# A change to a kernel

A Trainium2 kernel in raw Bass. Each change is traced through the code before it is run; then its result is given, and at the end why.

## The inputs

From the reference program:

~~~python
D_MODEL = 1024
BATCH = 1
SEQ = 512
DEPTH = 1
F32 = jnp.float32
EPS = 1e-6
MEM_LEN = 256
GRID_W = 64
CONV_W = 3
ML_HEADS = 4
ML_HEAD_DIM = 128
ML_WIDTH = ML_HEADS * ML_HEAD_DIM
ML_CHUNK = 64
NA_HEADS = 8
NA_HEAD_DIM = 64
NA_WIDTH = NA_HEADS * NA_HEAD_DIM
NA_WIN_ROWS_MAX = 8
NA_WIN_COLS = 16
XA_HEADS = 4
XA_HEAD_DIM = 128
XA_WIDTH = XA_HEADS * XA_HEAD_DIM
N_BRANCHES = 3
D_FF = 2816
IN_SPLITS = (ML_WIDTH, ML_WIDTH, ML_WIDTH, ML_WIDTH, 4 * ML_HEADS, 3 * NA_WIDTH, XA_WIDTH, N_BRANCHES * D_MODEL)
IN_WIDTH = sum(IN_SPLITS)
NEG_INIT = -1e30
DEPTH_2 = 2
N_A = DEPTH_2 // 2
N_B = DEPTH_2 - N_A
N_HEADS = 16
HEAD_DIM = D_MODEL // N_HEADS
Q_BLOCK = 128
_drawn_inputs = setup_inputs
def setup_inputs(seed=0):
    out = dict(first_inputs(seed))
    for name, value in second_inputs(seed + 1).items():
        if name != "x":
            out[name + "_2"] = value
    return out
def setup_inputs(seed=0):
    import zlib
    import numpy as np
    out = dict(_drawn_inputs(seed))
    spreads = {}
    factors = {'b_ml_igate': 8.0,
     'b_ml_conv': 7.156,
     'ml_norm_g': 2.826,
     'na_rpb': 5.397,
     'mem_norm_g': 8.0,
     'b_merge_gate': 8.0,
     'b_ffn_conv': 4.186,
     'attn_norm_2': 3.394,
     'ffn_norm_2': 5.395,
     'kv_norm_2': 28.728,
     'k_norm_2': 32.707,
     'q_norm_2': 27.253}
    for name, (base, spread) in spreads.items():
        noise = np.random.default_rng([zlib.crc32(name.encode()), seed]).standard_normal(out[name].shape)
        drawn = base * np.exp(spread * noise) if base else spread * noise
        out[name] = __import__('jax').numpy.asarray(drawn.astype(out[name].dtype))
    for name, factor in factors.items():
        out[name] = (out[name] * factor).astype(out[name].dtype)
    return out
~~~

## The kernel

This version passes the check below. Parts that the changes do not touch are left out, as marked.

~~~python
import numpy as np
import concourse.bass as bass
from concourse import mybir
F32 = mybir.dt.float32
F32R = mybir.dt.float32r
ALU = mybir.AluOpType
ACT = mybir.ActivationFunctionType
AX = mybir.AxisListType
P = 128
D = 1024
KB = D // P
S = 512
TB = S // P
M = 256
MB = M // P
F = 2816
FB = F // P
NSLOT = 4
UW = KB * P
EPS = 1e-6
NEG = -1e30
ML_H, XA_H, FA_PAIRS, NA_PAIRS = 4, 4, 8, 4
GRID = 64
RPB_R, RPB_C = 15, 31
RPB_W = GRID - 16 + RPB_C + GRID - 16
DOWN_KC = (8, 7, 7)
_COLS = [("mix_g", KB), ("mem_g", KB), ("mlc0", 8), ("mlc1", 8), ("mlc2", 8), ("mlb", 8), ("mlg", 4),
# ... lines 28 to 31 left out
COL, NCOL = {}, 0
for _n, _w in _COLS:
    COL[_n] = NCOL
    NCOL += _w
SLOTS = []
# ... lines 37 to 54 left out
UNITS = [u for u, _ in SLOTS if u is not None]
UIDX = {u: n for n, u in enumerate(UNITS)}
NATT = len(UNITS)
BIAS_AFTER = {("naq", 0): 0, ("naq", 1): 1, ("naq", 3): 2, ("mlq", 0): 3}
STEPS = [s for _, s in SLOTS if s is not None and s[0] in ("xa", "na")]
SIDX = {s: n for n, s in enumerate(STEPS)}
LEV = {}
VEV = {}
EXTRA = []
# ... lines 64 to 68 left out
    if _prev is not None and _prev[0] in ("memv", "nav", "mlv", "gate"):
        _ex.append(("tr",) + _prev)
    if _st is not None and _st[0] in ("ml", "end") and _st[1] >= 1 and _st[2] == 2:
# ... lines 72 to 79 left out
U, O = {}, {}
# ... lines 81 to 83 left out
    U[_n], O[_n] = _u, _o
    _u, _o = _u + _nu, _o + _no
FA_L = 7
_o = O["fa"] + FA_L * FA_PAIRS
for _n, _nu, _no in (("bout", 8, 8), ("up2", 44, 44), ("down2", 24, 8)):
    U[_n], O[_n] = _u, _o
    _u, _o = _u + _nu, _o + _no
NUNITS = _u
SPL = {"x": 0, "mem": 8, "out": 16, "down0": 24, "aout": 32, "down1": 40, "bout": 48}
NORM = {"x": 0, "mem": 1, "out": 2, "down0": 3, "aout": 4, "down1": 5, "bout": 6}
def two_blocks(nc, A, out):
    base = (nc.sbuf_base + 63) // 64 * 64
    top = [base]
    def fixed(name, shape, dt=F32):
        t = nc.alloc_sbuf_tensor_at(name, shape, dt, offset=top[0])
        n = 4
        for d in shape[1:]:
            n *= d
        top[0] += (n + 31) // 32 * 32
        return t
    X = fixed("X", [P, KB, S])
    XH = fixed("XH", [P, KB, S], F32R)
    XL = fixed("XL", [P, KB, S], F32R)
    RAW = fixed("RAW", [P, NSLOT, UW])
    WH = fixed("WH", [P, NSLOT, UW], F32R)
    WL = fixed("WL", [P, NSLOT, UW], F32R)
    R = fixed("R", [P, S])
    RM = fixed("RM", [P, M])
    SS = fixed("SS", [P, S])
    SQ = fixed("SQ", [P, S])
    TA = fixed("TA", [P, S])
    TC = fixed("TC", [P, S])
    TD = fixed("TD", [P, S])
    TE = fixed("TE", [P, S])
    ONES = fixed("ONES", [P, P])
    BLK = fixed("BLK", [P, P])
    IDN = fixed("IDN", [P, P])
    LO = fixed("LO", [P, P])
    UP = fixed("UP", [P, P])
    PAR = fixed("PAR", [P, NCOL])
    HB = fixed("HB", [P, 24])
    UT = fixed("UT", [P, TB, 64])
    EPSC = fixed("EPSC", [P, 1])
    MX = fixed("MX", [P, 2])
    NX = fixed("NX", [P, 2])
    RS = fixed("RS", [P, 2])
    RI = fixed("RI", [P, 2])
    zone = top[0]
    assert zone + 91 * 1024 <= nc.sbuf_usable_end, (zone, nc.sbuf_usable_end)
    def at(name, kib, shape, dt=F32):
        n = 4
        for d in shape[1:]:
            n *= d
        assert kib * 1024 + n <= 91 * 1024
        return nc.alloc_sbuf_tensor_at(name, shape, dt, offset=zone + int(kib * 1024))
    NM = at("NM", 90, [P, 2, P])
    Y = at("Y", 0, [P, 12, S])
    MEMT = at("MEMT", 0, [P, KB, M])
    SX = at("SX", 24, [P, 2, S])
    PT = at("PT", 28, [P, 2, S])
    PB = at("PB", 32, [P, 3, S])
    ZERO = at("ZERO", 32, [P, M])
    GU = at("GU", 34, [64, 2, S])
    Q = at("Q", 38, [P, 2, S])
    K = at("K", 42, [P, 2, S])
    V = at("V", 46, [P, 2, TB, P])
    SO = at("SO", 50, [P, 2, S])
    XQ = at("XQ", 38, [P, 4, S])
    MK = at("MK", 46, [P, 4, M])
    MV = at("MV", 50, [P, MB, 4 * P])
    GT = at("GT", 54, [64, 4, S])
    UE = at("UE", 54, [P, ML_H, 4, S])
    MH = at("MH", 62, [P, KB, M], F32R)
    ML = at("ML", 70, [P, KB, M], F32R)
    QN = at("QN", 62, [P, 2, S])
    KN = at("KN", 66, [P, 2, S])
    VN = at("VN", 70, [P, 2, TB, P])
    BN = at("BN", 74, [P, 2, 2, 14, GRID])
    FI = at("FI", 86, [P, 2, S])
    YH = at("YH", 24, [P, 12, S], F32R)
    YL = at("YL", 48, [P, 12, S], F32R)
    GH = at("GH", 0, [P, KB, S], F32R)
    GL = at("GL", 72, [P, KB, S], F32R)
    FH = at("FH", 0, [P, FB, S], F32R)
    FL = at("FL", 44, [P, FB, S], F32R)
    AH = at("AH", 0, [P, KB, S], F32R)
    AL = at("AL", 16, [P, KB, S], F32R)
    FQ = at("FQ", 32, [P, 2, S])
    FK = at("FK", 36, [P, 2, S])
    FV = at("FV", 40, [P, 2, TB, P])
    FG = at("FG", 44, [P, 2, S])
    FX = at("FX", 48, [P, 2, S])
    FP = at("FP", 52, [P, 2, S])
    CB = at("CB", 56, [P, 2, 2, S])
    FY = at("FY", 64, [P, KB, S])
    FC = at("FC", 80, [16, 3, S])
    NMR = at("NMR", 86, [P, 2, P], F32R)
    IDR = at("IDR", 87, [P, P], F32R)
    bank = [nc.alloc_psum_tensor(f"bank{b}", [P, S], F32) for b in range(8)]
    LB = bank[0:2]
    SB = bank[2:4]
    TRB = bank[4:6]
    OB = bank[6:8]
    NB = bank[7]
    gates_d = nc.dram_tensor("gates_scratch", [2, 64, S], F32, kind="Internal").ap()
    fc_d = nc.dram_tensor("forget_scratch", [16, S], F32, kind="Internal").ap()
    sem = nc.alloc_semaphore
    raw_full = [sem(f"raw_full{s}") for s in range(NSLOT)]
    hi_ready, lo_ready, unit_done = sem("hi_ready"), sem("lo_ready"), sem("unit_done")
    lin_free = sem("lin_free")
    x_in, par_in, mem_in, consts, masks = sem("x_in"), sem("par_in"), sem("mem_in"), sem("consts"), sem("masks")
    sq_ready, split_ready = sem("sq_ready"), sem("split_ready")
    fin_arg, fin_r = sem("fin_arg"), sem("fin_r")
    norm_sum, r_ready = sem("norm_sum"), sem("r_ready")
    epi_done, half_act, v_src, v_ready = sem("epi_done"), sem("half_act"), sem("v_src"), sem("v_ready")
    extra_full = sem("extra_full")
    s_full, s_read, mx_ready, p_exp, p_ready = (sem(n) for n in ("s_full", "s_read", "mx_ready", "p_exp", "p_ready"))
    t_full, t_out, pv_done, o_free = sem("t_full"), sem("t_out"), sem("pv_done"), sem("o_free")
    bias_in = [sem("bias_in0"), sem("bias_in1")]
# ... lines 203 to 205 left out
        sem(n) for n in ("e_arg", "e_ready", "ms_full", "ms_read", "mp_ready", "mpv_done", "nd_free"))
# ... lines 207 to 210 left out
        sem(n) for n in ("conv_ready", "glu_ready", "ff_ready", "ffh_ready", "ffl_ready"))
    a_ready, ah_ready, al_ready = sem("a_ready"), sem("ah_ready"), sem("al_ready")
    fgate_dve, fgate_act, fc_out = sem("fgate_dve"), sem("fgate_act"), sem("fc_out")
    cb_in = [sem("cb_in0"), sem("cb_in1")]
    q_raw, q_sq, q_sum, q_rs, fg_ready = (sem(n) for n in ("q_raw", "q_sq", "q_sum", "q_rs", "fg_ready"))
    f_src, f_trs, f_v, f_g, f_th, f_epi = (sem(n) for n in ("f_src", "f_trs", "f_v", "f_g", "f_th", "f_epi"))
    fs_full, fs_read, fmx, fp_exp, fp_ready, ft_full, ft_out, fpv, fo_free, fy = (
        sem(n) for n in ("fs_full", "fs_read", "fmx", "fp_exp", "fp_ready", "ft_full", "ft_out", "fpv", "fo_free",
                         "fy"))
    oh_ready, ol_ready = sem("oh_ready"), sem("ol_ready")
    out_done = sem("out_done")
    def col(name, n=0, rows=slice(0, P)):
        return PAR[rows, bass.ds(COL[name] + n, 1)]
    def blk(t, n):
        return t[:, bass.ds(n, 1), :].rearrange("p o s -> p (o s)")
# ... lines 226 to 228 left out
    def _(sp):
        def load(u0, j, i, per, src, width):
            s = (u0 + j) % NSLOT
            if u0 + j >= NSLOT:
                sp.wait_ge(lo_ready, i * per + (u0 + j - NSLOT + 1))
            sp.dma_start(RAW[:, s, 0:width], src).then_inc(raw_full[s], 16)
        def stream(name, w, iters, per):
            with sp.Fori(0, iters) as i:
                for j in range(per):
                    load(U[name], j, i, per, w[bass.ds(i * per + j, 1), :, :].rearrange("o p n -> p (o n)"), UW)
        def stream_down(name, w):
            with sp.Fori(0, 2) as i:
                for j in range(12):
                    k0 = sum(DOWN_KC[:j % 3]) * P
                    kw = DOWN_KC[j % 3] * P
                    load(U[name], j, i, 12,
                         w[bass.ds(i * 4 + j // 3, 1), :, k0:k0 + kw].rearrange("o p n -> p (o n)"), kw)
# ... lines 246 to 249 left out
        for u in range(NATT):
# ... lines 251 to 259 left out
            if heads:
                sp.wait_ge(gates_out, 32)
                if heads[0] == 0:
                    sp.wait_ge(v_ready, VEV[("gate", 0)] + 1)
                else:
                    sp.wait_ge(o_free, 2 + 4)
                for h in heads:
                    for g in range(2):
                        for d in range(2):
                            row = gates_d[g, 32 * d + h, :]
                            sp.dma_start(UE[:, h, 2 * g + d, :], row.partition_broadcast(P)).then_inc(ue_in, 16)
        with sp.Fori(0, 4) as i:
            for j in range(12):
# ... lines 273 to 280 left out
        stream("ain", A["w_ain"], 6, 4)
        stream("aout", A["w_aout"], 2, 4)
        stream("up1", A["w_up1"], 11, 4)
        stream_down("down1", A["w_down1"])
        load(U["f"], 0, 0, 0, A["w_f"], UW)
        for p in range(FA_PAIRS + 1):
            if p >= 1:
                pp = p - 1
                if pp == 0:
                    sp.wait_ge(fc_out, 16)
                if pp >= 2:
                    sp.wait_ge(fs_read, 8 * (pp - 1))
                for j in range(2):
                    sp.dma_start(CB[:, pp % 2, j, :], fc_d[2 * pp + j, :].partition_broadcast(P))\
                        .then_inc(cb_in[pp % 2], 16)
            if p < FA_PAIRS:
                for j in range(4):
                    load(U["fa"], 4 * p + j, 0, 0, A["w_fa"][4 * p + j, :, :], UW)
        stream("bout", A["w_bout"], 2, 4)
        stream("up2", A["w_up2"], 11, 4)
        stream_down("down2", A["w_down2"])
        for n in range(KB):
            sp.wait_ge(lin_free, O["down2"] + n + 3)
            sp.dma_start(out[n, :, :], X[:, n, :]).then_inc(out_done, 16)
        sp.wait_ge(out_done, 16 * KB)
    @block.gpsimd
    def _(pool):
        def lo(u0, j, i, per):
            s = (u0 + j) % NSLOT
            pool.wait_ge(hi_ready, i * per + (u0 + j + 1))
            nc.gpsimd.tensor_tensor(WL[:, s, :], RAW[:, s, :], WH[:, s, :].bitcast(F32), ALU.subtract)\
                .then_inc(lo_ready, 1)
        def los(name, iters, per):
            with pool.Fori(0, iters) as i:
                for j in range(per):
                    lo(U[name], j, i, per)
        for t, v in ((ONES, 1.0), (BLK, 0.0), (IDN, 0.0), (LO, 1.0), (UP, 1.0), (NM, 0.0), (EPSC, EPS), (ZERO, 0.0)):
            nc.gpsimd.memset(t[:], v).then_inc(consts, 1)
        pool.wait_ge(consts, 8)
        nc.gpsimd.memset(BLK[0:64, 0:64], 1.0)
        pool.drain()
        nc.gpsimd.memset(BLK[64:128, 64:128], 1.0)
        pool.drain()
        nc.gpsimd.affine_select(out=IDN[:], in_=IDN[:], compare_op=ALU.not_equal, fill=1.0, base=0,
                                pattern=[[-1, P]], channel_multiplier=1)
        nc.gpsimd.affine_select(out=LO[:], in_=LO[:], compare_op=ALU.is_ge, fill=0.0, base=0,
# ... lines 327 to 329 left out
        for half in range(2):
            r = slice(64 * half, 64 * half + 64)
            pool.drain()
            nc.gpsimd.affine_select(out=NM[r], in_=NM[r], compare_op=ALU.is_ge, fill=NEG, base=0,
                                    pattern=[[-64, 2], [1, P]], channel_multiplier=-1)
        pool.drain().then_inc(masks, 1)
        for u in range(NATT):
            lo(0, u, 0, 0)
# ... lines 338 to 367 left out
    def _(act):
        A_ = nc.scalar.activation
        def hi(u0, j, i, per):
            if not isinstance(i, int) or u0 + j + i * per < NUNITS:
                s = (u0 + j) % NSLOT
                act.wait_ge(raw_full[s], i * (16 * per // NSLOT) + 16 * ((u0 + j) // NSLOT + 1))
                if u0 + j >= NSLOT:
                    act.wait_ge(unit_done, i * per + (u0 + j - NSLOT + 1))
                A_(WH[:, s, :], RAW[:, s, :], ACT.Copy).then_inc(hi_ready, 1)
        AHEAD = 3
        def split(src, n, name, g, dst, width=S):
            c = SPL[name] + n
            if not (isinstance(c, int) and c == 0):
                act.wait_ge(split_ready, c)
            A_(SQ[:, 0:width], src, ACT.Square)
            A_(dst, src, ACT.Identity, scale=g).then_inc(sq_ready, 1)
        def rstd(name, dst, width, inv):
            act.wait_ge(norm_sum, NORM[name] + 1)
            A_(SQ[:, 0:width], NB[:, 0:width], ACT.Ln, scale=inv, bias=EPSC[:, 0:1])
            act.drain()
            A_(dst, SQ[:, 0:width], ACT.Exp, scale=-0.5).then_inc(r_ready, 1)
        act.wait_ge(par_in, 16)
        act.wait_ge(x_in, 64)
        for n in range(KB):
            split(X[:, n, :], n, "x", col("mix_g", n), XH[:, n, :])
        act.wait_ge(mem_in, 16)
        for n in range(KB):
            split(MEMT[:, n, :], n, "mem", col("mem_g", n), MH[:, n, :], M)
            if n < 3:
                hi(0, n, 0, 0)
        act.wait_ge(consts, 8)
        act.wait_ge(split_ready, 16)
        rstd("x", R[:], S, 1.0 / D)
        act.drain()
        rstd("mem", RM[:], M, 1.0 / D)
        na_y = 0
        for t, (un, st) in enumerate(SLOTS):
            u = UIDX[un] if un else None
# ... lines 406 to 414 left out
            if st and st[0] == "ml":
# ... lines 416 to 418 left out
                A_(SX[:, 0, P * s:S], SX[:, 0, P * s:S], ACT.Exp, scale=-1.0)
                A_(SX[:, 1, 0:P * (s + 1)], SX[:, 1, 0:P * (s + 1)], ACT.Exp, scale=-1.0).then_inc(e_ready, 1)
            if st and st[0] in ("ml", "end") and st[1] >= 1:
                h = st[1] - 1
                if st[2] == 2:
                    act.wait_ge(h_ready, h + 1)
                    A_(SQ[:], FI[:, 0, :], ACT.Square).then_inc(h_sq, 1)
                if st[2] == 3:
                    act.wait_ge(h_sum, h + 1)
# ... lines 428 to 462 left out
        with act.Fori(0, 4) as i:
            for n in range(2):
                for b in range(3):
                    hi(U["merge"], 6 * n + b + AHEAD, i, 12)
                    act.wait_ge(mg_arg, i * 6 + (3 * n + b + 1))
                    A_(TC[:] if b == 0 else TD[:] if b == 1 else TE[:], TA[:], ACT.Tanh, scale=0.5,
                       bias=HB[:, bass.ds(i * 2 + (b * 8 + n), 1)]).then_inc(mg_act, 1)
                for b in range(3):
                    hi(U["merge"], 6 * n + 3 + b + AHEAD, i, 12)
                act.wait_ge(mrg, i * 2 + (n + 1))
                A_(blk(GH, i * 2 + n), TA[:], ACT.Copy).then_inc(mrg_hi, 1)
        def residual(name, iters, per, outs, gain, last=False):
            def body(i, at_end):
                for j in range(per):
                    if not (at_end and j + AHEAD >= per):
                        hi(U[name], j + AHEAD, i, per)
                    if (j + 1) % (per // outs) == 0:
                        n = j // (per // outs)
                        nn = i * outs + n
                        if not last:
                            act.wait_ge(lin_free, i * outs + (O[name] + n + 3))
                            act.wait_ge(split_ready, i * outs + (SPL[name] + n))
                            A_(blk(XH, nn), blk(X, nn), ACT.Identity, scale=col(gain, nn))
                            if name == "down0":
                                A_(TE[:], blk(X, nn), ACT.Square, scale=col("fin", nn))
                            A_(SQ[:], blk(X, nn), ACT.Square).then_inc(sq_ready, 1)
            if last:
                body(0, False)
                body(1, True)
            else:
                with act.Fori(0, iters) as i:
                    body(i, False)
                act.wait_ge(split_ready, SPL[name] + KB)
                rstd(name, R[:], S, 1.0 / D)
        def up(name, l, iters, fn):
            with act.Fori(0, iters) as i:
                for n in range(2):
                    hi(U[name], 2 * n + AHEAD, i, 4)
                    act.wait_ge(conv_ready, i * 2 + (FB * l + n + 1))
                    A_(TD[:], TC[:], fn).then_inc(glu_ready, 1)
                    hi(U[name], 2 * n + 1 + AHEAD, i, 4)
                    act.wait_ge(ff_ready, i * 2 + (FB * l + n + 1))
                    A_(blk(FH, i * 2 + n), TA[:], ACT.Copy).then_inc(ffh_ready, 1)
        residual("out", 2, 4, 4, "fg0")
        up("up0", 0, 11, ACT.Gelu_apprx_tanh)
        residual("down0", 2, 12, 4, "ag0")
        act.wait_ge(fin_arg, 1)
        A_(TD[:], TD[:], ACT.Ln, scale=1.0 / D, bias=EPSC[:, 0:1])
        act.drain()
        A_(TD[:], TD[:], ACT.Exp, scale=-0.5).then_inc(fin_r, 1)
        with act.Fori(0, 2) as i:
            for n in range(4):
                for r in range(3):
                    hi(U["ain"], 3 * n + r + AHEAD, i, 12)
                act.wait_ge(a_ready, i * 4 + (n + 1))
                A_(blk(AH, i * 4 + n), TA[:], ACT.Copy).then_inc(ah_ready, 1)
        residual("aout", 2, 4, 4, "fg1")
        up("up1", 1, 11, ACT.Silu)
        residual("down1", 2, 12, 4, "kvg")
        act.wait_ge(unit_done, U["f"])
        with act.Fori(0, KB) as i:
            A_(blk(AH, i), blk(X, i), ACT.Identity, scale=col("ag1", i)).then_inc(ah_ready, 1)
        hi(U["f"], AHEAD, 0, 0)
        act.wait_ge(fgate_dve, 1)
        A_(FC[:, 2, :], FC[:, 2, :], ACT.Abs)
        act.drain()
        A_(FC[:, 2, :], FC[:, 2, :], ACT.Exp, scale=-1.0)
        act.drain()
        A_(FC[:, 2, :], FC[:, 2, :], ACT.Ln, bias=ONES[0:16, 0:1]).then_inc(fgate_act, 1)
        act.wait_ge(fgate_dve, 2)
        act.dma_start(fc_d[:, :], FC[:, 1, :]).then_inc(fc_out, 16)
        act.wait_ge(masks, 1)
        A_(NMR[:], NM[:], ACT.Copy)
        A_(IDR[:], IDN[:], ACT.Copy)
        act.drain()
        def o_split(n):
            act.wait_ge(fy, n + 1)
            if n == 0:
                act.wait_ge(unit_done, U["bout"])
            A_(AH[:, n, :], FY[:, n, :], ACT.Copy).then_inc(oh_ready, 1)
        for p in range(FA_PAIRS + 1):
            for s in range(4):
# ... lines 545 to 553 left out
                if p < FA_PAIRS and s in (1, 2):
                    act.wait_ge(q_sum, 2 * p + s)
                    A_(TD[:], LB[(O["fa"] + FA_L * p + (1, 3)[s - 1]) % 2][:], ACT.Ln, scale=1.0 / 64,
                       bias=EPSC[:, 0:1])
                    act.drain()
                    A_(TD[:], TD[:], ACT.Exp, scale=-0.5).then_inc(q_rs, 1)
                if p < FA_PAIRS and s < 2:
                    act.wait_ge(q_raw, 2 * p + s + 1)
                    A_(SQ[:], TA[:], ACT.Square).then_inc(q_sq, 1)
                if p < FA_PAIRS and s == 3:
                    act.wait_ge(f_g, p + 1)
                    A_(TE[:], TC[:], ACT.Exp, scale=-1.0).then_inc(f_th, 1)
                    act.drain()
                    A_(TE[:], TE[:], ACT.Ln, bias=ONES[:, 0:1])
                    act.drain()
                    A_(FG[:, p % 2, :], TE[:], ACT.Exp, scale=-1.0).then_inc(fg_ready, 1)
                if p >= 1:
                    for j in range(2):
# ... lines 572 to 584 left out
    def _(dve):
        v = nc.vector
        def split(src, n, name, g, h, l, width=S, acc=SS):
            dve.wait_ge(sq_ready, SPL[name] + n + 1 if isinstance(n, int) else n + (SPL[name] + 1))
            v.tensor_tensor(acc[:, 0:width], acc[:, 0:width], SQ[:, 0:width], ALU.add)
            v.scalar_tensor_tensor(out=l, in0=src, scalar=g, in1=h.bitcast(F32), op0=ALU.mult,
                                   op1=ALU.subtract).then_inc(split_ready, 1)
        dve.sem_inc(lin_free, 2)
        v.memset(SS[:], 0.0)
        v.memset(TD[:, 0:M], 0.0)
        dve.wait_ge(par_in, 16)
        v.tensor_scalar(HB[:], PAR[:, COL["bmg"]:COL["bmg"] + 24], 0.5, None, ALU.mult)
        ag = PAR[:, COL["ag0"]:COL["ag0"] + KB]
        v.tensor_tensor(ag, ag, PAR[:, COL["fin"]:COL["fin"] + KB], ALU.mult)
        v.tensor_scalar(PAR[:, COL["qn"]:COL["qn"] + 1], PAR[:, COL["qn"]:COL["qn"] + 1], 0.125, None, ALU.mult)
        dve.drain()
        for n in range(KB):
            split(X[:, n, :], n, "x", col("mix_g", n), XH[:, n, :], XL[:, n, :])
            dve.drain()
        for n in range(KB):
            split(MEMT[:, n, :], n, "mem", col("mem_g", n), MH[:, n, :], ML[:, n, :], M, TD)
            dve.drain()
        dve.wait_ge(r_ready, 2)
        def read_lin(ev, out_, in1, scalar=None):
            b = LB[LEV[ev] % 2]
            if scalar is None:
                v.tensor_tensor(out_, b[:, 0:in1.shape[1]], in1, ALU.mult).then_inc(lin_free, 1)
            else:
                v.scalar_tensor_tensor(out=out_, in0=b[:, 0:in1.shape[1]], scalar=scalar, in1=in1, op0=ALU.mult,
                                       op1=ALU.mult).then_inc(lin_free, 1)
        def conv3(c, taps, n, bias, off):
            mid = 0 - off
            w = [col(x, n) for x in taps]
# ... lines 618 to 638 left out
        MC = 0.25 * 128 ** -0.5
# ... lines 640 to 813 left out
        for n in range(12):
            dve.wait_ge(yh_ready, n + 1)
            v.tensor_tensor(YL[:, n, :], Y[:, n, :], YH[:, n, :].bitcast(F32), ALU.subtract).then_inc(mrg_lo, 1)
        with dve.Fori(0, 4) as i:
            for n in range(2):
                for b in range(3):
                    j = 6 * n + b
                    dve.wait_ge(unit_done, i * 12 + (U["merge"] + j + 1))
                    v.tensor_tensor(TA[:], LB[(O["merge"] + j) % 2][:], R[:], ALU.mult).then_inc(lin_free, 1)
                    dve.drain().then_inc(mg_arg, 1)
                    dve.wait_ge(mg_act, i * 6 + (3 * n + b + 1))
                for b in range(3):
                    j = 6 * n + 3 + b
                    g = (TC, TD, TE)[b]
                    dve.wait_ge(unit_done, i * 12 + (U["merge"] + j + 1))
                    v.scalar_tensor_tensor(out=g[:], in0=g[:], scalar=1.0, in1=LB[(O["merge"] + j) % 2][:],
                                           op0=ALU.add, op1=ALU.mult).then_inc(lin_free, 1)
                    dve.drain()
                    if b == 1:
                        v.tensor_tensor(TC[:], TC[:], TD[:], ALU.add)
                v.tensor_tensor(TC[:], TC[:], TE[:], ALU.add)
                dve.drain()
                v.tensor_scalar(TA[:], TC[:], 0.5, None, ALU.mult).then_inc(mrg, 1)
                dve.wait_ge(mrg_hi, i * 2 + (n + 1))
                v.tensor_tensor(blk(GL, i * 2 + n), TA[:], blk(GH, i * 2 + n).bitcast(F32), ALU.subtract)\
                    .then_inc(mrg_lo, 1)
                dve.drain()
        def residual(name, iters, per, outs, gain, last=False):
            v.memset(SS[:], 0.0)
            if name == "down0":
                v.memset(TC[:], 0.0)
            dve.drain()
            with dve.Fori(0, iters) as i:
                for n in range(outs):
                    nn = i * outs + n
                    dve.wait_ge(unit_done, i * per + (U[name] + (n + 1) * per // outs))
                    v.tensor_tensor(blk(X, nn), blk(X, nn), LB[(O[name] + n) % 2][:], ALU.add).then_inc(lin_free, 1)
                    if not last:
                        dve.drain()
                        dve.wait_ge(sq_ready, i * outs + (SPL[name] + n + 1))
                        v.tensor_tensor(SS[:], SS[:], SQ[:], ALU.add)
                        if name == "down0":
                            v.tensor_tensor(TC[:], TC[:], TE[:], ALU.add)
                        v.scalar_tensor_tensor(out=blk(XL, nn), in0=blk(X, nn), scalar=col(gain, nn),
                                               in1=blk(XH, nn).bitcast(F32), op0=ALU.mult, op1=ALU.subtract)\
                            .then_inc(split_ready, 1)
            if not last:
                dve.wait_ge(r_ready, NORM[name] + 1)
        def up(name, l, iters, off, taps, bias):
            with dve.Fori(0, iters) as i:
                for n in range(2):
                    nn = i * 2 + n
                    dve.wait_ge(unit_done, i * 4 + (U[name] + 2 * n + 1))
                    v.tensor_tensor(TA[:], LB[0 if (O[name] % 2) == 0 else 1][:], R[:], ALU.mult)\
                        .then_inc(lin_free, 1)
                    dve.drain()
                    conv3(TA, taps, nn, bias, off).then_inc(conv_ready, 1)
                    dve.wait_ge(unit_done, i * 4 + (U[name] + 2 * n + 2))
                    v.tensor_tensor(TE[:], LB[1 if (O[name] % 2) == 0 else 0][:], R[:], ALU.mult)\
                        .then_inc(lin_free, 1)
                    dve.drain()
                    dve.wait_ge(glu_ready, i * 2 + (FB * l + n + 1))
                    v.tensor_tensor(TA[:], TE[:], TD[:], ALU.mult).then_inc(ff_ready, 1)
                    dve.wait_ge(ffh_ready, i * 2 + (FB * l + n + 1))
                    v.tensor_tensor(blk(FL, nn), TA[:], blk(FH, nn).bitcast(F32), ALU.subtract).then_inc(ffl_ready, 1)
                    dve.drain()
        residual("out", 2, 4, 4, "fg0")
        up("up0", 0, 11, -1, ("fc00", "fc01", "fc02"), "fb0")
        residual("down0", 2, 12, 4, "ag0")
        v.tensor_tensor(TD[:], R[:], R[:], ALU.mult)
        dve.drain()
        v.tensor_tensor(TD[:], TD[:], bank[6][:], ALU.mult).then_inc(fin_arg, 1)
        dve.wait_ge(fin_r, 1)
        v.tensor_tensor(SQ[:], TD[:], R[:], ALU.mult)
        dve.drain()
        with dve.Fori(0, 2) as i:
            for n in range(4):
                for r, dst in enumerate((TE, TD, TA)):
                    j = 3 * n + r
                    dve.wait_ge(unit_done, i * 12 + (U["ain"] + j + 1))
                    v.tensor_tensor(dst[:], LB[(O["ain"] + j) % 2][:], SQ[:], ALU.mult).then_inc(lin_free, 1)
                v.scalar_tensor_tensor(out=blk(X, i * 4 + n), in0=blk(X, i * 4 + n), scalar=col("fin", i * 4 + n),
                                       in1=R[:], op0=ALU.mult, op1=ALU.mult)
                dve.drain()
                v.tensor_tensor(TA[:], TA[:], TD[:], ALU.mult)
                dve.drain()
                conv3(TA, ("ac0", "ac1", "ac2"), i * 4 + n, None, -2)
                dve.drain()
                v.tensor_tensor(TA[:], TC[:], TE[:], ALU.mult).then_inc(a_ready, 1)
                dve.wait_ge(ah_ready, i * 4 + (n + 1))
                v.tensor_tensor(blk(AL, i * 4 + n), TA[:], blk(AH, i * 4 + n).bitcast(F32), ALU.subtract)\
                    .then_inc(al_ready, 1)
                dve.drain()
        residual("aout", 2, 4, 4, "fg1")
        up("up1", 1, 11, -2, ("fc10", "fc11", "fc12"), None)
        residual("down1", 2, 12, 4, "kvg")
        with dve.Fori(0, KB) as i:
            dve.wait_ge(ah_ready, i + (KB + 1))
            v.scalar_tensor_tensor(out=blk(AL, i), in0=blk(X, i), scalar=col("ag1", i), in1=blk(AH, i).bitcast(F32),
                                   op0=ALU.mult, op1=ALU.subtract).then_inc(al_ready, 1)
        dve.wait_ge(unit_done, U["f"] + 1)
        v.tensor_tensor(TA[0:16, :], LB[O["f"] % 2][0:16, :], R[0:16, :], ALU.mult).then_inc(lin_free, 1)
        dve.drain()
        v.tensor_scalar(TA[0:16, :], TA[0:16, :], col("bf", 0, slice(0, 16)), None, ALU.add)
        dve.drain()
        v.tensor_scalar(FC[:, 0, :], TA[0:16, :], 0.0, None, ALU.min)
        v.tensor_copy(FC[:, 2, :], TA[0:16, :]).then_inc(fgate_dve, 1)
        dve.wait_ge(fgate_act, 1)
        v.tensor_tensor(FC[:, 0, :], FC[:, 2, :], FC[:, 0, :], ALU.subtract)
        v.memset(TE[0:16, :], 1.0)
        dve.drain()
        v.tensor_tensor_scan(FC[:, 1, :], TE[0:16, :], FC[:, 0, :], 0.0, ALU.mult, ALU.add).then_inc(fgate_dve, 1)
        def o_split(n):
            dve.wait_ge(oh_ready, n + 1)
            v.tensor_tensor(AL[:, n, :], FY[:, n, :], AH[:, n, :].bitcast(F32), ALU.subtract).then_inc(ol_ready, 1)
        def o_gate(pp):
            dve.wait_ge(fpv, 8 * (pp + 1))
            dve.wait_ge(fg_ready, pp + 1)
            v.tensor_tensor(FY[:, pp, :], OB[0][:], FG[:, pp % 2, :], ALU.mult).then_inc(fo_free, 1)
            dve.drain().then_inc(fy, 1)
        for p in range(FA_PAIRS + 1):
            o0 = O["fa"] + FA_L * p
            for s in range(4):
                if p >= 1:
# ... lines 938 to 940 left out
                    if s == 0:
                        dve.wait_ge(cb_in[pp % 2], 32 * (pp // 2 + 1))
                    for j in range(2):
                        dve.wait_ge(fs_full, 2 * g + j + 1)
                        if g >= 1:
                            dve.wait_ge(ft_full, 2 * g + j - 1)
                        v.tensor_tensor_reduce(out=FX[:, j, 0:nk], in0=SB[j][:, 0:nk], in1=CB[:, pp % 2, j, 0:nk],
                                               scale=1.0, scalar=NEG, op0=ALU.add, op1=ALU.max,
                                               accum_out=MX[:, j:j + 1]).then_inc(fs_read, 1)
                        dve.drain()
                        v.tensor_scalar(NX[:, j:j + 1], MX[:, j:j + 1], -1.0, None, ALU.mult).then_inc(fmx, 1)
# ... lines 952 to 957 left out
                if p < FA_PAIRS:
# ... lines 959 to 965 left out
                    if s == 3:
                        dve.wait_ge(f_trs, p + 1)
                        v.tensor_copy(FV[:, p % 2, :, :], LB[(o0 + 5) % 2][:].rearrange("p (t c) -> p t c", c=P))\
                            .then_inc(lin_free, 1)
                        dve.drain().then_inc(f_v, 1)
                    dve.wait_ge(unit_done, U["fa"] + 4 * p + s + 1)
                    b = LB[(o0 + (0, 2, 4, 6)[s]) % 2]
                    if s < 2:
                        v.tensor_tensor(TA[:], b[:], R[:], ALU.mult).then_inc(lin_free, 1)
                        dve.drain().then_inc(q_raw, 1)
                    elif s == 2:
                        if p:
                            dve.wait_ge(f_th, p)
                        v.tensor_tensor(TC[:], b[:], R[:], ALU.mult).then_inc(lin_free, 1)
                        dve.drain().then_inc(f_src, 1)
                    else:
                        v.tensor_tensor(TC[:], b[:], R[:], ALU.mult).then_inc(lin_free, 1)
                        dve.drain()
                        v.tensor_scalar(TC[:], TC[:], -87.0, None, ALU.max)
# ... lines 985 to 997 left out
    def _(pe):
        mm = nc.tensor.matmul
        def unit(u0, j, i, per, kc, xh, xl, k0, dst, start=True, stop=True, width=S, ready=None, before_last=None):
            s = (u0 + j) % NSLOT
            pe.wait_ge(lo_ready, i * per + (u0 + j + 1))
            for k in range(kc):
                if before_last and k == kc - 1:
# ... lines 1005 to 1011 left out
                last = mm(dst[:, 0:width], WL[:, s, w], a, start=False, stop=stop and k == kc - 1)
            last.then_inc(unit_done, 1)
        def norm(name, src, width, total):
            pe.wait_ge(split_ready, total)
            if NORM[name]:
                pe.wait_ge(r_ready, NORM[name])
            if name == "down0":
                mm(bank[6][:], ONES[:], TC[:], start=True, stop=True)
            mm(NB[:, 0:width], ONES[:], src, start=True, stop=True).then_inc(norm_sum, 1)
        pe.wait_ge(consts, 8)
        pe.wait_ge(masks, 1)
        norm("x", SS[:], S, 16)
        norm("mem", TD[:, 0:M], M, 16)
        def need(un):
            pe.wait_ge(epi_done, UIDX[un] + 1)
# ... lines 1027 to 1141 left out
        def linear(name, iters, per, xh, xl, ready, norm_of=None, before_last=None):
            def body(i, first):
                for j in range(per):
                    pe.wait_ge(lin_free, i * per + (O[name] + j + 1))
                    if first and j == 0:
                        unit(U[name], j, i, per, KB, xh, xl, 0, LB[O[name] % 2], ready=ready,
                             before_last=before_last)
                        if norm_of:
                            norm(norm_of, SS[:], S, SPL[norm_of] + KB)
                    else:
                        unit(U[name], j, i, per, KB, xh, xl, 0, LB[(O[name] + j) % 2])
# ... lines 1153 to 1155 left out
        def down(name, l):
            with pe.Fori(0, 2) as i:
                for j in range(12):
                    if j % 3 == 0:
                        pe.wait_ge(lin_free, i * 4 + (O[name] + j // 3 + 1))
                    k0 = sum(DOWN_KC[:j % 3])
                    unit(U[name], j, i, 12, DOWN_KC[j % 3], FH, FL, k0, LB[(O[name] + j // 3) % 2],
                         start=j % 3 == 0, stop=j % 3 == 2, ready=(ffl_ready, FB * l + k0) if j < 3 else None)
        def after(name):
            return (split_ready, SPL[name])
# ... lines 1166 to 1175 left out
        def f_products(pp, s):
            g = 4 * pp + s
            for j in range(2):
                pe.wait_ge(ft_out, 2 * g + j + 1)
                if s == 0 and j == 0:
                    pe.wait_ge(f_v, pp + 1)
                    if pp:
                        pe.wait_ge(fo_free, pp)
                for k in range(s + 1):
                    last = mm(OB[0][64 * j:64 * j + 64, P * s:P * (s + 1)], FV[:, pp % 2, k, 64 * j:64 * j + 64],
                              FP[:, j, k * P:(k + 1) * P], start=k == 0, stop=k == s)
                last.then_inc(fpv, 1)
# ... lines 1188 to 1241 left out
def _units(w):
    k, n = w.shape
    return np.ascontiguousarray(w.reshape(k // P, P, n // P, P).transpose(2, 1, 0, 3).reshape(n // P, P, k))
def _cols(v):
    return np.asarray(v).reshape(-1, P).T
def kernel(**inp):
# ... lines 1248 to 1269 left out
    def pairs(w, parts):
        u = _units(w)
        n = len(u) // parts
        return np.ascontiguousarray(u.reshape(parts, n, P, -1).transpose(1, 0, 2, 3).reshape(parts * n, P, -1))
# ... lines 1274 to 1288 left out
    par = {"mix_g": g["mix_norm_g"][0], "mem_g": g["mem_norm_g"][0], "mlb": g["b_ml_conv"][0],
# ... lines 1290 to 1292 left out
           "kn": np.tile(g["k_norm_2"], 2), "qn": np.tile(g["q_norm_2"][0], 2)}
# ... lines 1294 to 1312 left out
    aps = {k: nc.dram_tensor("in_" + k, a.shape, F32, kind="ExternalInput").ap() for k, a in arrays.items()}
    out = nc.dram_tensor("out_x", (KB, P, S), F32, kind="ExternalOutput").ap()
# ... lines 1315 to 1318 left out
~~~

## The check

Each version is built for the chip and then run in the instruction-level simulator with its race detector on. The run must end, and the outputs must be finite and agree with the reference within bounds. A version can fail by a data race, a semaphore race, a deadlock, NaN or inf, wrong values, a read of memory that it has not written, or a refusal by the build. The simulator fills memory that was never written with NaN and refuses most reads of bytes that still belong to an earlier tile. The race detector takes semaphore waits and drains, with what follows from them, as order. Queue order serves between TensorE's matmuls and transposes, except in the row-tile case below; on another engine it does not order a compute instruction's write after an earlier compute instruction's read, whatever the distance. It also counts as data races, when nothing orders them, two engines on one PSUM bank and 32-partition quadrant, reads included; two matmuls from different row tiles of one tiling mode into one bank and quadrant; and two Pool instructions in which different Q7 cores both read or both write the same 16 partitions, the cores being counted from each operand's start partition. A wait on an engine's compute instruction covers its earlier compute instructions. Most reads of SBUF or PSUM bytes last written under another tensor's name are refused, padding included.

## Change 1, to the kernel above

~~~diff
--- before.py
+++ after.py
@@ -123,7 +123,8 @@
     PAR = fixed("PAR", [P, NCOL])
     HB = fixed("HB", [P, 24])
     UT = fixed("UT", [P, TB, 64])
-    EPSC = fixed("EPSC", [P, 1])
+    EPSC = fixed("EPSC", [P, 2])
+    GE = fixed("GE", [P, KB])
     MX = fixed("MX", [P, 2])
     NX = fixed("NX", [P, 2])
     RS = fixed("RS", [P, 2])
@@ -191,9 +192,10 @@
     raw_full = [sem(f"raw_full{s}") for s in range(NSLOT)]
     hi_ready, lo_ready, unit_done = sem("hi_ready"), sem("lo_ready"), sem("unit_done")
     lin_free = sem("lin_free")
+    par_ready = sem("par_ready")
     x_in, par_in, mem_in, consts, masks = sem("x_in"), sem("par_in"), sem("mem_in"), sem("consts"), sem("masks")
     sq_ready, split_ready = sem("sq_ready"), sem("split_ready")
-    fin_arg, fin_r = sem("fin_arg"), sem("fin_r")
+    fin_sum, fin_r = sem("fin_sum"), sem("fin_r")
     norm_sum, r_ready = sem("norm_sum"), sem("r_ready")
     epi_done, half_act, v_src, v_ready = sem("epi_done"), sem("half_act"), sem("v_src"), sem("v_ready")
     extra_full = sem("extra_full")
@@ -284,18 +286,18 @@
         stream_down("down1", A["w_down1"])
         load(U["f"], 0, 0, 0, A["w_f"], UW)
         for p in range(FA_PAIRS + 1):
-            if p >= 1:
-                pp = p - 1
-                if pp == 0:
-                    sp.wait_ge(fc_out, 16)
-                if pp >= 2:
-                    sp.wait_ge(fs_read, 8 * (pp - 1))
-                for j in range(2):
-                    sp.dma_start(CB[:, pp % 2, j, :], fc_d[2 * pp + j, :].partition_broadcast(P))\
-                        .then_inc(cb_in[pp % 2], 16)
-            if p < FA_PAIRS:
-                for j in range(4):
+            for j in range(4):
+                if p < FA_PAIRS:
                     load(U["fa"], 4 * p + j, 0, 0, A["w_fa"][4 * p + j, :, :], UW)
+                if p >= 1 and j == 0:
+                    pp = p - 1
+                    if pp == 0:
+                        sp.wait_ge(fc_out, 16)
+                    if pp >= 2:
+                        sp.wait_ge(fs_read, 8 * (pp - 1))
+                    for h in range(2):
+                        sp.dma_start(CB[:, pp % 2, h, :], fc_d[2 * pp + h, :].partition_broadcast(P))\
+                            .then_inc(cb_in[pp % 2], 16)
         stream("bout", A["w_bout"], 2, 4)
         stream("up2", A["w_up2"], 11, 4)
         stream_down("down2", A["w_down2"])
@@ -317,6 +319,7 @@
         for t, v in ((ONES, 1.0), (BLK, 0.0), (IDN, 0.0), (LO, 1.0), (UP, 1.0), (NM, 0.0), (EPSC, EPS), (ZERO, 0.0)):
             nc.gpsimd.memset(t[:], v).then_inc(consts, 1)
         pool.wait_ge(consts, 8)
+        nc.gpsimd.memset(EPSC[:, 1:2], EPS * EPS)
         nc.gpsimd.memset(BLK[0:64, 0:64], 1.0)
         pool.drain()
         nc.gpsimd.memset(BLK[64:128, 64:128], 1.0)
@@ -396,6 +399,11 @@
             if n < 3:
                 hi(0, n, 0, 0)
         act.wait_ge(consts, 8)
+        act.wait_ge(masks, 1)
+        act.wait_ge(par_ready, 1)
+        A_(GE[:], GE[:], ACT.Ln, bias=EPSC[:, 0:1])
+        act.drain()
+        A_(GE[:], GE[:], ACT.Exp, scale=0.5)
         act.wait_ge(split_ready, 16)
         rstd("x", R[:], S, 1.0 / D)
         act.drain()
@@ -471,7 +479,7 @@
                     hi(U["merge"], 6 * n + 3 + b + AHEAD, i, 12)
                 act.wait_ge(mrg, i * 2 + (n + 1))
                 A_(blk(GH, i * 2 + n), TA[:], ACT.Copy).then_inc(mrg_hi, 1)
-        def residual(name, iters, per, outs, gain, last=False):
+        def residual(name, iters, per, outs, gain, last=False, between=None):
             def body(i, at_end):
                 for j in range(per):
                     if not (at_end and j + AHEAD >= per):
@@ -484,7 +492,7 @@
                             act.wait_ge(split_ready, i * outs + (SPL[name] + n))
                             A_(blk(XH, nn), blk(X, nn), ACT.Identity, scale=col(gain, nn))
                             if name == "down0":
-                                A_(TE[:], blk(X, nn), ACT.Square, scale=col("fin", nn))
+                                A_(TE[:], blk(X, nn), ACT.Square, scale=GE[:, bass.ds(nn, 1)])
                             A_(SQ[:], blk(X, nn), ACT.Square).then_inc(sq_ready, 1)
             if last:
                 body(0, False)
@@ -493,6 +501,14 @@
                 with act.Fori(0, iters) as i:
                     body(i, False)
                 act.wait_ge(split_ready, SPL[name] + KB)
+                if name == "down0":
+                    act.wait_ge(fin_sum, 1)
+                    A_(SQ[:], bank[6][:], ACT.Ln, scale=1.0 / D, bias=EPSC[:, 1:2])
+                    act.drain()
+                    A_(TD[:], SQ[:], ACT.Exp, scale=-0.5).then_inc(fin_r, 1)
+                    act.drain()
+                if between:
+                    between()
                 rstd(name, R[:], S, 1.0 / D)
         def up(name, l, iters, fn):
             with act.Fori(0, iters) as i:
@@ -506,10 +522,6 @@
         residual("out", 2, 4, 4, "fg0")
         up("up0", 0, 11, ACT.Gelu_apprx_tanh)
         residual("down0", 2, 12, 4, "ag0")
-        act.wait_ge(fin_arg, 1)
-        A_(TD[:], TD[:], ACT.Ln, scale=1.0 / D, bias=EPSC[:, 0:1])
-        act.drain()
-        A_(TD[:], TD[:], ACT.Exp, scale=-0.5).then_inc(fin_r, 1)
         with act.Fori(0, 2) as i:
             for n in range(4):
                 for r in range(3):
@@ -518,20 +530,12 @@
                 A_(blk(AH, i * 4 + n), TA[:], ACT.Copy).then_inc(ah_ready, 1)
         residual("aout", 2, 4, 4, "fg1")
         up("up1", 1, 11, ACT.Silu)
-        residual("down1", 2, 12, 4, "kvg")
-        act.wait_ge(unit_done, U["f"])
-        with act.Fori(0, KB) as i:
-            A_(blk(AH, i), blk(X, i), ACT.Identity, scale=col("ag1", i)).then_inc(ah_ready, 1)
+        def other_split():
+            act.wait_ge(unit_done, U["f"])
+            with act.Fori(0, KB) as i:
+                A_(blk(AH, i), blk(X, i), ACT.Identity, scale=col("ag1", i)).then_inc(ah_ready, 1)
+        residual("down1", 2, 12, 4, "kvg", between=other_split)
         hi(U["f"], AHEAD, 0, 0)
-        act.wait_ge(fgate_dve, 1)
-        A_(FC[:, 2, :], FC[:, 2, :], ACT.Abs)
-        act.drain()
-        A_(FC[:, 2, :], FC[:, 2, :], ACT.Exp, scale=-1.0)
-        act.drain()
-        A_(FC[:, 2, :], FC[:, 2, :], ACT.Ln, bias=ONES[0:16, 0:1]).then_inc(fgate_act, 1)
-        act.wait_ge(fgate_dve, 2)
-        act.dma_start(fc_d[:, :], FC[:, 1, :]).then_inc(fc_out, 16)
-        act.wait_ge(masks, 1)
         A_(NMR[:], NM[:], ACT.Copy)
         A_(IDR[:], IDN[:], ACT.Copy)
         act.drain()
@@ -560,6 +564,16 @@
                 if p < FA_PAIRS and s < 2:
                     act.wait_ge(q_raw, 2 * p + s + 1)
                     A_(SQ[:], TA[:], ACT.Square).then_inc(q_sq, 1)
+                if p == 0 and s == 0:
+                    act.wait_ge(fgate_dve, 1)
+                    A_(FC[:, 2, :], FC[:, 2, :], ACT.Abs)
+                    act.drain()
+                    A_(FC[:, 2, :], FC[:, 2, :], ACT.Exp, scale=-1.0)
+                    act.drain()
+                    A_(FC[:, 2, :], FC[:, 2, :], ACT.Ln, bias=ONES[0:16, 0:1]).then_inc(fgate_act, 1)
+                if p == 0 and s == 1:
+                    act.wait_ge(fgate_dve, 2)
+                    act.dma_start(fc_d[:, :], FC[:, 1, :]).then_inc(fc_out, 16)
                 if p < FA_PAIRS and s == 3:
                     act.wait_ge(f_g, p + 1)
                     A_(TE[:], TC[:], ACT.Exp, scale=-1.0).then_inc(f_th, 1)
@@ -595,9 +609,11 @@
         dve.wait_ge(par_in, 16)
         v.tensor_scalar(HB[:], PAR[:, COL["bmg"]:COL["bmg"] + 24], 0.5, None, ALU.mult)
         ag = PAR[:, COL["ag0"]:COL["ag0"] + KB]
-        v.tensor_tensor(ag, ag, PAR[:, COL["fin"]:COL["fin"] + KB], ALU.mult)
+        fin = PAR[:, COL["fin"]:COL["fin"] + KB]
+        v.tensor_tensor(ag, ag, fin, ALU.mult)
+        v.tensor_tensor(GE[:], fin, fin, ALU.mult)
         v.tensor_scalar(PAR[:, COL["qn"]:COL["qn"] + 1], PAR[:, COL["qn"]:COL["qn"] + 1], 0.125, None, ALU.mult)
-        dve.drain()
+        dve.drain().then_inc(par_ready, 1)
         for n in range(KB):
             split(X[:, n, :], n, "x", col("mix_g", n), XH[:, n, :], XL[:, n, :])
             dve.drain()
@@ -838,7 +854,7 @@
                 v.tensor_tensor(blk(GL, i * 2 + n), TA[:], blk(GH, i * 2 + n).bitcast(F32), ALU.subtract)\
                     .then_inc(mrg_lo, 1)
                 dve.drain()
-        def residual(name, iters, per, outs, gain, last=False):
+        def residual(name, iters, per, outs, gain, last=False, between=None):
             v.memset(SS[:], 0.0)
             if name == "down0":
                 v.memset(TC[:], 0.0)
@@ -857,6 +873,8 @@
                         v.scalar_tensor_tensor(out=blk(XL, nn), in0=blk(X, nn), scalar=col(gain, nn),
                                                in1=blk(XH, nn).bitcast(F32), op0=ALU.mult, op1=ALU.subtract)\
                             .then_inc(split_ready, 1)
+            if between:
+                between()
             if not last:
                 dve.wait_ge(r_ready, NORM[name] + 1)
         def up(name, l, iters, off, taps, bias):
@@ -879,13 +897,7 @@
                     dve.drain()
         residual("out", 2, 4, 4, "fg0")
         up("up0", 0, 11, -1, ("fc00", "fc01", "fc02"), "fb0")
-        residual("down0", 2, 12, 4, "ag0")
-        v.tensor_tensor(TD[:], R[:], R[:], ALU.mult)
-        dve.drain()
-        v.tensor_tensor(TD[:], TD[:], bank[6][:], ALU.mult).then_inc(fin_arg, 1)
-        dve.wait_ge(fin_r, 1)
-        v.tensor_tensor(SQ[:], TD[:], R[:], ALU.mult)
-        dve.drain()
+        residual("down0", 2, 12, 4, "ag0", between=lambda: (dve.wait_ge(fin_r, 1), v.tensor_copy(SQ[:], TD[:])))
         with dve.Fori(0, 2) as i:
             for n in range(4):
                 for r, dst in enumerate((TE, TD, TA)):
@@ -906,11 +918,13 @@
                 dve.drain()
         residual("aout", 2, 4, 4, "fg1")
         up("up1", 1, 11, -2, ("fc10", "fc11", "fc12"), None)
-        residual("down1", 2, 12, 4, "kvg")
-        with dve.Fori(0, KB) as i:
-            dve.wait_ge(ah_ready, i + (KB + 1))
-            v.scalar_tensor_tensor(out=blk(AL, i), in0=blk(X, i), scalar=col("ag1", i), in1=blk(AH, i).bitcast(F32),
-                                   op0=ALU.mult, op1=ALU.subtract).then_inc(al_ready, 1)
+        def other_split():
+            with dve.Fori(0, KB) as i:
+                dve.wait_ge(ah_ready, i + (KB + 1))
+                v.scalar_tensor_tensor(out=blk(AL, i), in0=blk(X, i), scalar=col("ag1", i),
+                                       in1=blk(AH, i).bitcast(F32), op0=ALU.mult, op1=ALU.subtract)\
+                    .then_inc(al_ready, 1)
+        residual("down1", 2, 12, 4, "kvg", between=other_split)
         dve.wait_ge(unit_done, U["f"] + 1)
         v.tensor_tensor(TA[0:16, :], LB[O["f"] % 2][0:16, :], R[0:16, :], ALU.mult).then_inc(lin_free, 1)
         dve.drain()
@@ -918,11 +932,8 @@
         dve.drain()
         v.tensor_scalar(FC[:, 0, :], TA[0:16, :], 0.0, None, ALU.min)
         v.tensor_copy(FC[:, 2, :], TA[0:16, :]).then_inc(fgate_dve, 1)
-        dve.wait_ge(fgate_act, 1)
-        v.tensor_tensor(FC[:, 0, :], FC[:, 2, :], FC[:, 0, :], ALU.subtract)
         v.memset(TE[0:16, :], 1.0)
         dve.drain()
-        v.tensor_tensor_scan(FC[:, 1, :], TE[0:16, :], FC[:, 0, :], 0.0, ALU.mult, ALU.add).then_inc(fgate_dve, 1)
         def o_split(n):
             dve.wait_ge(oh_ready, n + 1)
             v.tensor_tensor(AL[:, n, :], FY[:, n, :], AH[:, n, :].bitcast(F32), ALU.subtract).then_inc(ol_ready, 1)
@@ -973,6 +984,12 @@
                     if s < 2:
                         v.tensor_tensor(TA[:], b[:], R[:], ALU.mult).then_inc(lin_free, 1)
                         dve.drain().then_inc(q_raw, 1)
+                        if p == 0 and s == 0:
+                            dve.wait_ge(fgate_act, 1)
+                            v.tensor_tensor(FC[:, 0, :], FC[:, 2, :], FC[:, 0, :], ALU.subtract)
+                            dve.drain()
+                            v.tensor_tensor_scan(FC[:, 1, :], TE[0:16, :], FC[:, 0, :], 0.0, ALU.mult, ALU.add)\
+                                .then_inc(fgate_dve, 1)
                     elif s == 2:
                         if p:
                             dve.wait_ge(f_th, p)
@@ -1016,7 +1033,7 @@
             if NORM[name]:
                 pe.wait_ge(r_ready, NORM[name])
             if name == "down0":
-                mm(bank[6][:], ONES[:], TC[:], start=True, stop=True)
+                mm(bank[6][:], ONES[:], TC[:], start=True, stop=True).then_inc(fin_sum, 1)
             mm(NB[:, 0:width], ONES[:], src, start=True, stop=True).then_inc(norm_sum, 1)
         pe.wait_ge(consts, 8)
         pe.wait_ge(masks, 1)
~~~

### Trace

1. Hunks in order.
 - `EPSC` becomes `[P, 2]`, and new `GE` is `[P, KB]`. `EPSC` keeps its padded 32 bytes and `GE` adds 32.
 - Semaphore `par_ready` is added and `fin_arg` becomes `fin_sum`.
 - SP: the `CB` loads move behind weight load j = 0 of each pair step.
 - Pool: one memset of `EPSC[:, 1:2]`.
 - ACT start: waits on `masks` and `par_ready`, then Ln and Exp in place on `GE`.
 - ACT `residual`: `between` is added, the Square into `TE` scales by `GE`, and for down0 an Ln of `bank[6]` into `SQ` is followed by an Exp into `TD`. The old `fin_arg` block goes.
 - ACT: `AH` for the other norm moves ahead of down1's `rstd`, and the forget-gate work on `FC` moves into p = 0.
 - DVE: `GE` product, `par_ready`, `between`, down0 copies `TD` to `SQ`, `AL` moves ahead of the `r_ready` wait, `FC` work moves into p = 0.
 - PE: the `bank[6]` matmul increments `fin_sum`.

2. `EPSC`. `memset(t[:], v)` fills both columns with 1e-6. After `pool.wait_ge(consts, 8)`, column 1 gets 1e-12. The next memset, `BLK[0:64, 0:64]`, also starts at partition 0, so each core keeps its own partitions. `BLK[64:128]`, which starts elsewhere, stands behind a `pool.drain()`. ACT reads `EPSC` only after `act.wait_ge(masks, 1)`, an increment placed on a later drain. That access is ordered.

3. `GE`. DVE writes fin·fin after `par_in`, and `dve.drain().then_inc(par_ready, 1)` follows. ACT waits for it, takes Ln(g² + 1e-6), drains, and takes Exp at scale 0.5, so `GE` = sqrt(g² + eps). Is `GE` finished when used as a scale? `rstd("x", ...)` holds an `act.drain()` after that Exp, well before down0. The Pool's `masks` increment depends on no ACT step in the printed lines, so the new wait forms no visible cycle.

4. Is the new formula equal to the old one? The old result was R · rsqrt(R²·Σg²x²/D + eps), with 1/R² = Σx²/D + eps. Moving R inside gives rsqrt(Σg²x²/D + eps·Σx²/D + eps²) = rsqrt(Σ(g² + eps)x²/D + eps²). That is `GE` squared under the sum with bias `EPSC[:, 1:2]`. The values agree on paper.

5. SP order. For p = 1, `load(U["fa"], 4, ...)` waits for `lo_ready` at U["fa"] + 1, then SP waits on `fc_out` 16. ACT now issues that DMA at p = 0, s = 1, after `q_raw` 2, `q_sum` 1 and `fgate_dve` 2. Those need units fa+0 and fa+1, loaded in p = 0. If ACT's hi of fa+4 comes first at s = 1 (lines 545 to 553 are left out), that unit is already loaded before the `fc_out` wait. At p = 3, the `fs_read` 8 wait concerns pair 0, which DVE completes in its p = 1. At p = 8 only `CB` for pp = 7 is loaded. Each parity receives 32 per pair, matching `32 * (pp // 2 + 1)`.

6. Forget gate. DVE p = 0, s = 0 raises `q_raw` 1 through its drain, then waits on `fgate_act` 1. ACT at s = 0 waits `q_raw` 1, squares, waits `fgate_dve` 1 (raised before the loop), runs Abs, Exp and Ln with drains, and raises `fgate_act`. No cycle. DVE subtracts, drains, scans and raises `fgate_dve` 2. `TE[0:16]` still holds 1.0, since ACT's `TE` write waits on `f_g` 1 at s = 3. Its increment is in left-out DVE lines and is not needed for the finding below.

7. down1. ACT writes `AH` after `act.wait_ge(unit_done, U["f"])`, by which time down1's reads of `FH` and `FL` are finished. DVE writes `AL` after `ah_ready` values 9 to 16. Neither needs the norm result. `NMR` and `IDR` at 86 and 87 KiB lie inside `FL` (44 to 88 KiB). The removed fgate wait no longer covers them, but that same `unit_done` wait precedes their writes. The removed `masks` wait has its earlier copy.

8. down0 on ACT. After `split_ready` 32, ACT waits `fin_sum` 1, which the matmul into `bank[6]` raises. ACT then reads bank 6 while PE writes `NB`, bank 7, so the banks differ. It runs:
 `A_(SQ[:], bank[6][:], ACT.Ln, ...)`, drain, `A_(TD[:], SQ[:], ACT.Exp, ...).then_inc(fin_r, 1)`, drain.
 The earlier `SQ` reads by DVE are covered by `split_ready`. Next comes `rstd("down0", R[:], S, 1.0 / D)`, which waits `norm_sum` 4 and then executes `A_(SQ[:, 0:width], NB[:, 0:width], ACT.Ln, ...)`, drain, and `A_(dst, SQ[:, 0:width], ACT.Exp, ...).then_inc(r_ready, 1)`.

9. down0 on DVE. The lambda runs `dve.wait_ge(fin_r, 1)` and `v.tensor_copy(SQ[:], TD[:])`. In `residual`, `between()` stands before `dve.wait_ge(r_ready, NORM[name] + 1)`. Does anything separate this write of `SQ` from the `SQ` write and read in step 8? `fin_r` rises before ACT's `rstd`. ACT's only wait there is `norm_sum` 4, raised by PE, whose `norm` waits on `split_ready` 32 and `r_ready` 3; none comes from DVE's copy. In the other direction, DVE waits for `r_ready` 4 only after the copy is issued. So DVE's write of `SQ[:]` and ACT's Ln write and Exp read of the same 2 KiB per partition are unordered. The old code wrote `SQ` on DVE only after `residual` had passed its `r_ready` wait, and that protection is lost.

10. What would each ordering do? If the copy lands between the Ln and the Exp, `R` becomes an Exp of the wrong data. If it lands before the Ln, `SQ` holds the log of the mean when "ain" multiplies by it. Only a copy after the Exp's read gives the right `SQ`. The values can therefore be wrong too, but the detector reports the pair whatever the timing.

11. A second weakness in the same place: the old `dve.drain()` after the `SQ` write is gone. The first "ain" `tensor_tensor` reads `SQ`, with only the waits on `r_ready` 4 and `unit_done` between. Neither signal follows from the copy: `r_ready` 4 comes from ACT, and the first "ain" unit comes from PE. The Trainium skill's VectorE page states that a same-engine read-after-write is unsafe without a semaphore, an intervening op or strict ordering. The later write of `TD` after the copy's read of it lacks a drain as well.

12. Weighing. The startup, the formula, the SP reorder, the down1 move and the forget gate show no printed fault. The `SQ` conflict of step 9 exists on every schedule and is met at the end of down0, before the missing drain of step 11 matters. The forecast is a data race on `SQ` between DVE's copy and ACT's `rstd`, ahead of any value comparison.

Verdict before the run: it fails with a data race (chance of passing: 3 in 100).

### Result

The version failed with a data race.

~~~text
RaceCondition: Single-core race (core 0)
WRITE(SQ_58) without proper synchronization with prior op WRITE(SQ_58) which is DVE instruction #847, but this WRITE is only synchronized with DVE instructions through #846.
Prior Instruction I-5786 : DVE TensorCopy wait:S[fin_r]>=1 out=[dt.float32@SQ_58_set:[[512, 128], [1, 512]]] in=[dt.float32@TD_61_set:[[512, 128], [1, 512]]] 
Current Instruction I-2841 : ACT Activation wait:S[norm_sum]>=4 out=[dt.float32@SQ_58_set:[[512, 128], [1, 512]]] in=[dt.float32@bank7_set:[[512, 128], [1, 512]], dt.float32@EPSC_71_set:[[2, 128], [1, 1]], 0.0009765625, 0] func=ActivationFunctionType.Ln 
~~~

## Trying a fix

Step 9 found it: DVE's TensorCopy (#847, waiting `fin_r` 1) and ACT's Ln (waiting `norm_sum` 4) write `SQ` unordered. The copy must follow `residual`'s `r_ready` 4 wait, which covers `rstd`'s Exp read too. Step 11's missing drain belongs behind it.

~~~diff
--- before.py
+++ after.py
@@ -898,5 +898,8 @@
         residual("out", 2, 4, 4, "fg0")
         up("up0", 0, 11, -1, ("fc00", "fc01", "fc02"), "fb0")
-        residual("down0", 2, 12, 4, "ag0", between=lambda: (dve.wait_ge(fin_r, 1), v.tensor_copy(SQ[:], TD[:])))
+        residual("down0", 2, 12, 4, "ag0")
+        dve.wait_ge(fin_r, 1)
+        v.tensor_copy(SQ[:], TD[:])
+        dve.drain()
         with dve.Fori(0, 2) as i:
             for n in range(4):
~~~

`r_ready` 4 rises on the Exp that last reads `SQ`, so the copy now follows both ACT accesses. The drain then separates it from the `SQ` reads and the `TD` write in "ain". No count changes, and neither ACT nor PE waits for this copy, so no cycle arises. What remains is a second fault hidden behind the first, in the moved down1 split or forget gate, whose surrounding lines are partly left out; their printed waits look complete. Chance of passing: 86 in 100.

The patched version passed the check.

The run confirms the order; the patched version was not run on a chip. The fault is cured and the patch orders no more than is needed: the copy's overlap with ACT's `rstd` is given up, and it cannot stay while both use `SQ`. The drain was not tested alone. "neither ACT nor PE waits for this copy" holds only for direct waits: PE's later `lin_free` waits in "ain" count DVE work behind it. No cycle follows, since `fin_r` and `r_ready` 4 precede the copy.

## Why change 1 failed

The deciding rule is that two engines may not write the same bytes with no wait between them. It comes from the check. Before the change, DVE's write of `SQ` stood behind the `r_ready` wait in `residual`, so ACT's Ln and Exp were over. The Trainium skill's architecture overview also calls unsynced concurrent access a real hazard, so a chip could multiply "ain" by a logarithm or spoil `R` (not run).

The trace in hindsight. The forecast was right, and step 9, which decided it, holds: none of ACT's waits there comes from DVE's copy. Step 10 has one false sentence: a copy that lands between the Ln and the Exp also leaves the right `SQ`, and spoils only `R`. Only a copy after the Exp's read gives both right.

The counts hold: `split_ready` 24 + 8 = 32, `norm_sum` 3 + 1 = 4, `r_ready` 3 then 4, `ah_ready` 9 to 16, `fs_read` 8 at p = 3.

Steps 5 and 6 leaned on left-out lines (545 to 553, and the `f_g` increment). The patched version passes with those places unchanged, so the check finds nothing in them there.

Step 11's second weakness, the missing drain, was never reported. The patched version adds the drain in the same patch, so no run shows what the check would say without it.

To carry over. When a write to a shared scratch buffer moves ahead of a wait, list every use of that buffer on the other engine which that wait used to cover, and check that some other wait, or what follows from one, still orders each of those uses against the write. A semaphore raised before those uses does not do so by itself.
